# A change to a kernel

A Trainium2 kernel in Tile. Each change is traced through the code before it is run; then its result is given, and at the end why.

## The inputs

From the reference program:

~~~python
D_MODEL = 1024
BATCH = 1
SEQ = 512
DEPTH = 2
N_MIXERS = 4
N_MEM = 256
EPS = 1e-6
NEG = -1e30
D_FF = ((8 * D_MODEL // 3 + 255) // 256) * 256
POOL_WINDOWS = (2, 4, 8, 16)
POOL_GROUP = D_MODEL // len(POOL_WINDOWS)
NSA_HEADS = 16
NSA_KV_HEADS = 4
NSA_HEAD_DIM = D_MODEL // NSA_HEADS
NSA_CMP_BLOCK = 32
NSA_CMP_STRIDE = 16
NSA_SEL_BLOCK = 64
NSA_N_SELECT = 16
NSA_WINDOW = 512
NSA_CMP_HIDDEN = 4 * NSA_HEAD_DIM
NSA_Q_BLOCK = 64
NSA_KV_WIDTH = NSA_KV_HEADS * NSA_HEAD_DIM
NSA_FORCE = 1e4
NSA_IN_WIDTH = D_MODEL + 6 * NSA_KV_WIDTH + 3 * NSA_HEADS
GLA_HEADS = 4
GLA_DK = D_MODEL // 2 // GLA_HEADS
GLA_DV = D_MODEL // GLA_HEADS
GLA_GATE_RANK = 16
GLA_TAU = 16.0
GLA_CHUNK = 64
GLA_IN_WIDTH = 2 * GLA_HEADS * GLA_DK + 2 * GLA_HEADS * GLA_DV + GLA_GATE_RANK
CONV_WIDTH = 31
XATTN_HEADS = 4
XATTN_HEAD_DIM = D_MODEL // XATTN_HEADS
kernel_name = "hybrid_pool_nsa_gla_conv_macaron"
F32 = jnp.float32
~~~

The reference program's inputs, by name, type and shape:

~~~text
x: float32 [1, 512, 1024]
mem: float32 [1, 256, 1024]
ffn1_norm: float32 [2, 1024]
ffn1_w_in: float32 [2, 1024, 5632]
ffn1_w_out: float32 [2, 2816, 1024]
mix_norm: float32 [2, 1024]
xattn_norm: float32 [2, 1024]
mem_norm: float32 [2, 1024]
xattn_w_q: float32 [2, 1024, 1024]
xattn_w_kv: float32 [2, 1024, 2048]
xattn_w_o: float32 [2, 1024, 1024]
ffn2_norm: float32 [2, 1024]
ffn2_w_in: float32 [2, 1024, 5632]
ffn2_w_out: float32 [2, 2816, 1024]
pool_w: float32 [1, 4, 256, 256]
pool_b: float32 [1, 1024]
pool_scale: float32 [1, 1024]
nsa_w_in: float32 [1, 1024, 2608]
nsa_cmp_pos: float32 [1, 2, 32, 64]
nsa_cmp_w1: float32 [1, 2, 2048, 256]
nsa_cmp_w2: float32 [1, 2, 256, 64]
nsa_w_o: float32 [1, 1024, 1024]
gla_w_in: float32 [0, 1024, 3088]
gla_w_gate_up: float32 [0, 16, 512]
gla_b_gate: float32 [0, 512]
gla_norm: float32 [0, 256]
gla_w_o: float32 [0, 1024, 1024]
conv_w_in: float32 [0, 1024, 2048]
conv_b_in: float32 [0, 2048]
conv_dw: float32 [0, 31, 1024]
conv_b_dw: float32 [0, 1024]
conv_ln_g: float32 [0, 1024]
conv_ln_b: float32 [0, 1024]
conv_w_out: float32 [0, 1024, 1024]
conv_b_out: float32 [0, 1024]
final_norm: float32 [1024]
~~~

## The kernel

This version passes the check below. Parts that the changes do not touch are left out, as marked.

~~~python
import numpy as np
import concourse.bass as bass
import concourse.tile as tile
from concourse import mybir
from concourse.masks import make_identity, make_causal_mask
F32 = mybir.dt.float32
F32R = mybir.dt.float32r
BF16 = mybir.dt.bfloat16
AF = mybir.ActivationFunctionType
ALU = mybir.AluOpType
AX = mybir.AxisListType
P = 128
D = 1024
S = 512
NMEM = 256
DK = D // P
DFF = 2816
FK = DFF // P
NT = S // P
# ... lines 20 to 22 left out
POOL_WINDOWS = (2, 4, 8, 16)
XH = 4
XDH = D // XH
NG = 4
NR = 4
DH = 64
KVW = NG * DH
NCMP = 31
CB = 32
HID = 256
COL_KC = D
COL_VC = D + KVW
COL_KS = D + 2 * KVW
COL_VS = D + 3 * KVW
COL_KW = D + 4 * KVW
COL_VW = D + 5 * KVW
# ... lines 39 to 44 stand in the diff
    for k in range(k0, k1):
        for name, c0 in outs:
            yield (name, k * P, c0, P)
def segs_dense(outs, k0=0, k1=DK):
# ... lines 49 to 60 left out
def segs_memk(l, hd):
    yield from segs_dense(cols(f"xattn_w_kv/{l}", hd * XDH, 2))
# ... lines 63 to 65 left out
            yield (f"xattn_w_kv/{l}", k * P, D + half * 512, 512)
def segs_xattn(l):
    q, o = cols(f"xattn_w_q/{l}", 0, DK), cols(f"xattn_w_o/{l}", 0, DK)
    yield from segs_first(q[:4], 0, DK)
# ... lines 70 to 77 stand in the diff
W_NSA = "nsa_w_in/0"
def segs_nsa_v(br):
    for k in range(DK):
        yield (W_NSA, k * P, COL_VW if br else COL_VS, KVW + 48 * br)
# ... lines 82 to 87 left out
def segs_nsa_k(g):
    yield from segs_dense([("nsa_w_k", g * P)])
def segs_nsa_q(g, c):
    yield from segs_dense(cols(W_NSA, g * 256 + c * P, 1))
# ... lines 92 to 105 stand in the diff
    yield from segs_dense(cols(W_NSA, COL_KC, 2))
    yield from segs_dense(cols(W_NSA, COL_VC, 2))
    yield from segs_nsa_v(1)
    yield from segs_nsa_w1(0)
    yield from segs_nsa_k(0)
    yield from segs_nsa_q(0, 0)
    yield from segs_nsa_w2(0)
    yield from segs_nsa_w1(1)
    yield from segs_nsa_q(0, 1)
    yield from segs_nsa_w2(1)
    for g in range(NG):
# ... lines 117 to 120 left out
    yield from segs_dense(cols("nsa_w_o/0", 0, DK), 6, 8)
def all_segs():
    for l in range(DEPTH):
        yield from segs_ffn("ffn1", l)
# ... lines 125 to 133 stand in the diff
        yield from segs_ffn("ffn2", l)
def plan():
    tiles, cur, n, off = [], [], 0, 0
    for s in all_segs():
# ... lines 138 to 140 left out
            cur, n = [], 0
        cur.append(s)
        n += s[3]
    tiles.append((cur, off, n))
# ... lines 145 to 151 stand in the diff
        self.pos = 0
        self.raw, self.hl = [], []
        self.use_pool = False
    def load(self, n):
        while len(self.raw) < min(n, len(TILES)):
            _, off, w = TILES[len(self.raw)]
            r = self.raw_pool.tile([P, WT], F32, name="wraw")
# ... lines 159 to 161 left out
    def split(self, n):
        while len(self.hl) < min(n, len(TILES)):
            self.load(len(self.hl) + self.RAW)
            t = len(self.hl)
            w = TILES[t][2]
            self.hl.append(self.hl_pool.tile([P, 2, WT], F32R, name="whl"))
# ... lines 168 to 172 left out
    def low(self, t):
        w, hl = TILES[t][2], self.hl[t]
        eng = self.nc.gpsimd if self.use_pool and t % 2 else self.nc.vector
        eng.tensor_sub(hl[:, 1, :w], self.raw[t][:, :w], hl[:, 0, :w].bitcast(F32))
    def take(self, *seg):
# ... lines 178 to 180 left out
        if j == 0:
            self.split(t + self.AHEAD + 1)
        self.pos += 1
        c = sum(s[3] for s in segs[:j])
        hl = self.hl[t]
        return hl[:, 0, c:c + seg[3]], hl[:, 1, c:c + seg[3]]
class Kernel:
# ... lines 188 to 202 left out
    def bank(self, name="ps"):
        return self.psum.tile([P, 512], F32, name=name, tag="ps")
# ... lines 205 to 212 left out
    def run(self):
        tc, nc = self.tc, self.nc
        pool = tc.tile_pool
        with pool(name="const", bufs=1) as const, pool(name="tmps", bufs=5) as self.tmps, \
                pool(name="small", bufs=4) as self.small, pool(name="bc", bufs=1) as self.bc, \
                pool(name="xg", bufs=DK) as self.xgp, \
                pool(name="raw", bufs=Stream.RAW) as rawp, pool(name="hl", bufs=Stream.HL) as hlp, \
                pool(name="psum", bufs=8, space=bass.MemoryType.PSUM) as self.psum:
            self.const = const
            self.ws = Stream(nc, self.wts, rawp, hlp)
            self.identf = const.tile([P, P], F32, name="identf")
            make_identity(nc, self.identf)
            self.ones = const.tile([P, 1], F32, name="ones")
            nc.gpsimd.memset(self.ones, 1.0)
            self.eps = const.tile([P, 1], F32, name="eps")
            nc.gpsimd.memset(self.eps, EPS)
            warm = const.tile([P, 1], F32, name="warm")
            nc.scalar.activation(warm, self.eps, AF.Silu)
            self.vecsb = const.tile([P, len(VECS) * DK], F32, name="vecsb")
            nc.scalar.dma_start(self.vecsb, self.vecs)
            self.x = [const.tile([P, S], F32, name=f"x{k}") for k in range(DK)]
            self.xg = [None] * DK
            for k in range(DK):
# ... lines 236 to 248 stand in the diff
            self.ffn("ffn2", 1, None, final=True)
            assert self.ws.pos == len(self.ws.where)
    def b2(self, name, dtype=F32R):
        return self.att.tile([P, S], dtype, name=name, tag="b2", bufs=self.n_b2)
    def b4(self, name):
        return self.att.tile([P, 2, S], F32R, name=name, tag="b4", bufs=4)
    def b8(self, name):
        return self.att.tile([P, 4 * S], F32R, name=name, tag="b8", bufs=3)
    def pair(self, name):
        return self.b2(name), self.b2(name)
    def gained(self, k, g):
        nc = self.nc
        t = self.xgp.tile([P, 2, S], F32R, name="xg")
        gc = self.vec(g, k)
        nc.scalar.activation(t[:, 0, :], self.x[k], AF.Copy, scale=gc)
        nc.vector.scalar_tensor_tensor(t[:, 1, :], self.x[k], gc, t[:, 0, :].bitcast(F32),
                                       op0=ALU.mult, op1=ALU.subtract)
        self.xg[k] = (t[:, 0, :], t[:, 1, :])
    def squared(self, k, eng=None):
        nc = self.nc
        if k == 0:
            self.sqsum = self.bc.tile([P, S], F32, name="sqsum")
            nc.scalar.activation(self.sqsum, self.x[k], AF.Square)
        else:
            sq = self.tmp("sq")
            nc.scalar.activation(sq, self.x[k], AF.Square)
            (eng or nc.vector).tensor_add(self.sqsum, self.sqsum, sq)
    def stage_x(self, k, g, eng=None):
# ... lines 277 to 280 left out
        self.squared(k, eng)
    def rms_cols(self, sums, nt, tag):
        nc = self.nc
        ps = self.bank("psn")
        for i in range(nt):
            for j, sq in enumerate(sums):
                nc.tensor.matmul(ps[:, i:i + 1], sq[:, i * P:(i + 1) * P], self.ones, start=j == 0,
                                 stop=j == len(sums) - 1)
        sd = self.small.tile([P, nt], F32, name="sd")
        nc.scalar.activation(sd, ps[:, :nt], AF.Sqrt, bias=self.eps, scale=1.0 / D)
        rcol = self.small.tile([P, nt], F32, name="rcol" + tag, bufs=1 if tag else 2)
        nc.vector.reciprocal(rcol, sd)
        return rcol
    def spread(self, rcol, nt):
        pb = self.bank("psb")
        for i in range(nt):
            self.nc.tensor.transpose(pb[:, i * P:(i + 1) * P], rcol[:, i:i + 1].to_broadcast([P, P]), self.identf)
        return pb[:, :nt * P]
    def norm_a(self):
        self.rcol = self.rms_cols([self.sqsum], NT, "")
    def norm_b(self):
        self.rbc = self.bc.tile([P, S], F32, name="rbc")
        self.nc.scalar.copy(self.rbc, self.spread(self.rcol, NT))
    def first(self, pss, outs, xs, k0=0, k1=DK, hooks=None):
        for k in range(k0, k1):
            if hooks and k in hooks:
                hooks[k]()
            for ps, (name, c0) in zip(pss, outs):
                self.mm3(ps, self.ws.take(name, k * P, c0, P), xs[k], k == 0, k == DK - 1)
    def dense_steps(self, ps, out, xs, k0=0, k1=DK):
        for k in range(k0, k1):
            w = self.ws.take(out[0], k * P, out[1], P)
# ... lines 313 to 319 stand in the diff
    def ffn(self, f, l, gnext, opening=False, mid=(), final=False):
        nc = self.nc
        mid = iter(mid)
        with self.tc.tile_pool(name="ht", bufs=FK, reuse_waits="tile") as htp:
            hT = []
            def act(psg, psu):
                g, u = self.tmp("g"), self.tmp("u")
                nc.vector.tensor_mul(g, psg, self.rbc)
                nc.scalar.activation(g, g, AF.Silu)
                nc.vector.tensor_mul(u, psu, self.rbc)
                nc.vector.tensor_mul(u, u, g)
                h = htp.tile([P, 2, S], F32R, name="hT")
                self.split((h[:, 0, :], h[:, 1, :]), u)
                hT.append((h[:, 0, :], h[:, 1, :]))
            outs = ffn_outs(f, l)
            pss = [self.bank("psf") for _ in range(4)]
            if opening:
                for k in range(2):
                    self.gained(k, f"{f}_norm/{l}")
                    self.ws.split(k + 1)
                hooks = {k: lambda k=k: self.gained(k + 2, f"{f}_norm/{l}") for k in range(DK - 2)}
                self.first(pss, outs[:4], self.xg, hooks=hooks)
                for k in range(DK):
                    self.squared(k)
            else:
                self.first(pss, outs[:4], self.xg, hooks={3: self.norm_a, 5: self.norm_b})
                act(*pss[:2])
                act(*pss[2:])
            for i in range(2, FK):
                psg, psu = self.bank("psg"), self.bank("psu")
                self.dense(psg, outs[2 * i], self.xg)
                if opening and i == 2:
                    self.norm_a()
                self.dense(psu, outs[2 * i + 1], self.xg)
                if opening and i == 2:
                    self.norm_b()
# ... lines 356 to 358 left out
            for m, out in enumerate(cols(f"{f}_w_out/{l}", 0, DK)):
                ps = self.bank("psy")
                self.dense(ps, out, hT, 0, FK)
                nc.vector.scalar_tensor_tensor(self.x[m], ps, 0.5, self.x[m], op0=ALU.mult, op1=ALU.add)
                if final:
                    self.stage_out(m)
                else:
                    self.stage_x(m, gnext)
                next(mid, None)
    def stage_out(self, k):
# ... lines 369 to 376 left out
        y = self.xgp.tile([P, S], F32, name="y", tag="xg")
        nc.scalar.activation(y, self.x[k], AF.Copy, scale=self.vec("final_norm", k))
        self.y.append(y)
        if k == DK - 1:
            row = self.spread(self.rms_cols([self.sqsum, sq], NT, ""), NT)
            rbc = self.bc.tile([P, S], F32, name="rbc")
            nc.scalar.copy(rbc, row)
            for j in range(DK):
                if j % 4 == 3:
                    nc.gpsimd.tensor_mul(self.y[j], self.y[j], rbc)
# ... lines 387 to 390 left out
    def mem_prep(self, l):
        nc = self.nc
        self.mg = []
        for k2 in range(DK // 2):
# ... lines 395 to 397 left out
            for b in range(2):
                gc = self.vec(f"mem_norm/{l}", 2 * k2 + b)
                nc.scalar.activation(t[:, 0, b, :], m[:, b, :], AF.Copy, scale=gc)
                nc.vector.scalar_tensor_tensor(t[:, 1, b, :], m[:, b, :], gc, t[:, 0, b, :].bitcast(F32),
                                               op0=ALU.mult, op1=ALU.subtract)
# ... lines 403 to 419 left out
    def mem_k(self, l, hd):
        nc = self.nc
        if hd == 0:
            self.kT = []
        if hd % 2 == 0:
            self.kpair = [self.b4("kT").rearrange("p h (c n) -> p h c n", n=NMEM) for _ in range(2)]
# ... lines 426 to 436 stand in the diff
        for half in range(2):
            ps = [self.bank("psv") for _ in range(2)]
            for k in range(DK):
                wv = self.ws.take(f"xattn_w_kv/{l}", k * P, D + half * 512, 512)
# ... lines 441 to 473 stand in the diff
        nc.vector.scalar_tensor_tensor(t[1], p, gc, t[0].bitcast(F32), op0=ALU.mult, op1=ALU.subtract)
# ... lines 475 to 514 stand in the diff
    def xattn(self, l, gnext):
        nc = self.nc
        q, oT, prs, pTs = [None] * DK, [], {}, {}
        rq = self.small.tile([P, NT], F32, name="rq", bufs=2)
        def norm():
            self.norm_a()
            nc.vector.tensor_scalar(rq, self.rcol, XDH ** -0.5, None, op0=ALU.mult)
# ... lines 522 to 525 left out
        def proj(c):
            ps = self.bank("psq")
            self.dense(ps, qouts[c], self.xg)
            qsplit(c, ps)
        def scores(hd):
            pr = []
            sums = self.small.tile([P, NT], F32, name="sums")
            for i2 in range(2):
                ps = self.bank("pss").rearrange("p (b n) -> p b n", b=2)
                for b in range(2):
                    i = 2 * i2 + b
                    for dc in range(2):
                        a = tuple(t[:, i * P:(i + 1) * P] for t in q[2 * hd + dc])
                        self.mm3(ps[:, b, :], a, tuple(t[:, dc, :] for t in self.kT[hd]), dc == 0, dc == 1)
                mx = self.small.tile([P, 2], F32, name="mx")
                nc.vector.tensor_reduce(mx, ps, axis=AX.X, op=ALU.max)
                nm = self.small.tile([P, 2], F32, name="nm")
                nc.vector.scalar_tensor_tensor(nm, mx, -1.0, rq[:, 2 * i2:2 * i2 + 2], op0=ALU.mult, op1=ALU.mult)
                p2 = self.b2("prx", F32).rearrange("p (b n) -> p b n", b=2)
                for b in range(2):
                    i = 2 * i2 + b
                    nc.scalar.activation(p2[:, b, :], ps[:, b, :], AF.Exp, bias=nm[:, b:b + 1],
                                         scale=rq[:, i:i + 1], accum_out=sums[:, i:i + 1])
                    pr.append(p2[:, b, :])
            prs[hd] = pr, sums
        def normalised(hd):
            pr, sums = prs[hd]
            nc.vector.reciprocal(sums, sums)
            for i in range(NT):
                nc.gpsimd.tensor_scalar(pr[i], pr[i], sums[:, i:i + 1], 1.0, op0=ALU.mult, op1=ALU.mult)
        def transposed(hd):
            pr = prs[hd][0]
            pT = self.b8("pTx").rearrange("p (k l n) -> p k l n", k=2, l=2)
            for kb in range(2):
                ps = self.bank("pst")
                for i in range(NT):
                    nc.tensor.transpose(ps[:, i * P:(i + 1) * P], pr[i][:, kb * P:(kb + 1) * P], self.identf)
                self.split((pT[:, kb, 0, :], pT[:, kb, 1, :]), ps)
            pTs[hd] = pT
        def values(hd):
            pT = pTs[hd]
            for dc in range(2):
                ps = self.bank("pso")
                c0 = (hd % 2) * 256 + dc * P
                for kb in range(2):
                    self.mm3(ps, tuple(t[:, c0:c0 + P] for t in self.v[kb][hd // 2]),
                             (pT[:, kb, 0, :], pT[:, kb, 1, :]), kb == 0, kb == 1)
                t = self.pair("ox")
                self.split(t, ps)
                oT.append(t)
# ... lines 576 to 612 left out
    def nsa(self, gnext):
        nc, small, att = self.nc, self.small, self.att
        xg = self.xg
        self.ws.use_pool = True
        rq = att.tile([P, NT], F32, name="rqn")
        def norm():
# ... lines 619 to 626 left out
        for r in range(NR):
            m = maskc[r * CB:(r + 1) * CB, :]
            nc.gpsimd.affine_select(out=m, in_=m, compare_op=ALU.is_ge, fill=NEG, base=-(CB - 1),
                                    pattern=[[1, S]], channel_multiplier=-(CB // 2))
        anyv = att.tile([P, 1], F32, name="anyv")
        nc.gpsimd.memset(anyv, 1.0)
        nc.gpsimd.affine_select(out=anyv, in_=anyv, compare_op=ALU.is_ge, fill=0.0, base=-(CB - 1),
                                pattern=[[0, 1]], channel_multiplier=1)
        bmask = att.tile([P, NR], F32, name="bmask")
        nc.gpsimd.memset(bmask, 1.0)
        nc.gpsimd.affine_select(out=bmask, in_=bmask, compare_op=ALU.is_ge, fill=0.0, base=0,
                                pattern=[[-CB, NR]], channel_multiplier=1)
        nc.gpsimd.affine_select(out=bmask, in_=bmask, compare_op=ALU.is_ge, fill=0.0, base=CB - 1,
                                pattern=[[CB, NR]], channel_multiplier=-1)
        pos = att.tile([P, 2, 32], F32, name="pos")
        nc.sync.dma_start(pos, self.posd)
        gt = att.tile([P, NT, 48], F32, name="gates")
# ... lines 644 to 648 left out
        def vproj(br, hooks):
            n = KVW + 48 * br
            ps = [self.bank("psv") for _ in range(NT)]
            for k in range(DK):
                if k in hooks:
                    hooks[k]()
                wv = self.ws.take(W_NSA, k * P, COL_VW if br else COL_VS, n)
                for i in range(NT):
                    self.mm3(ps[i][:, :n], tuple(t[:, i * P:(i + 1) * P] for t in xg[k]), wv, k == 0, k == DK - 1)
            for i in range(NT):
                rc = self.rcol[:, i:i + 1]
                pv = ps[i][:, :KVW].rearrange("p (g d) -> p g d", g=NG)
                t = self.b2("nv").rearrange("p (g d) -> p g d", g=NG)
                vh, vl = t[:, :, :DH], t[:, :, DH:]
                nc.scalar.activation(vh, pv, AF.Copy, scale=rc)
                nc.vector.scalar_tensor_tensor(vl, pv, rc, vh.bitcast(F32), op0=ALU.mult, op1=ALU.subtract)
                if br:
                    nc.scalar.activation(gt[:, i, :], ps[i][:, KVW:n], AF.Sigmoid, scale=rc)
                v[br].append(t)
        def blocks(kv):
            kc = [self.b8("kc").rearrange("p (c n) -> p c n", c=16) for _ in range(2)]
            for pr in range(2):
                ps = self.bank("psc")
                self.dense(ps, (W_NSA, (COL_VC if kv else COL_KC) + pr * P), xg)
                kf = self.tmp("kf")
                nc.vector.tensor_mul(kf, ps, self.rbc)
                for b in range(2):
                    g = 2 * pr + b
                    blk = self.tmp("blk")
                    nc.gpsimd.memset(blk, 0.0)
                    blk3 = blk.rearrange("p (c n) -> p c n", n=CB)
                    half = slice(b * 64, (b + 1) * 64)
                    src = kf[half].rearrange("p (n c q) -> p q c n", q=2, c=8)
                    for q in range(2):
                        for n0 in range(2):
                            nc.vector.tensor_add(
                                blk3[q * 64:(q + 1) * 64, n0 * 8:(n0 + 1) * 8, :NCMP], src[:, q, :, n0:n0 + NCMP],
                                pos[half, kv, n0 * 16 + q:(n0 + 1) * 16:2][:, :, None].to_broadcast([64, 8, NCMP]))
                    self.split([t[:, :, g * CB:(g + 1) * CB] for t in kc], blk3)
            return kc
        def hidden(kv, kc):
            ps = self.bank("psh")
            for c in range(16):
                w1 = self.ws.take("nsa_cmp_w1", kv * 2048 + c * P, 0, HID)
                self.mm3(ps[:, :HID], [t[:, c, :] for t in kc], w1, c == 0, c == 15)
            hid = self.tmp("hid")
            nc.scalar.activation(hid[:, :HID], ps[:, :HID], AF.Gelu_apprx_tanh)
            return hid
        def hidden_t(hid):
            pt = self.bank("pst")
            for c in range(2):
                nc.tensor.transpose(pt[:, c * P:(c + 1) * P], hid[:, c * P:(c + 1) * P], self.identf)
            return pt[:, :HID]
        def w2(kv):
            return [self.ws.take("nsa_cmp_w2", kv * 256 + c * P, 0, P) for c in range(2)]
        def cmp_k_hidden(hid):
            hT = self.pair("hidT")
            self.split([t[:, :HID] for t in hT], hidden_t(hid))
            return hT
        def cmp_k(hT):
            ps = self.bank("psk")
            for c, w in enumerate(w2(0)):
                self.mm3(ps[:, :P], w, [t[:, c * P:(c + 1) * P] for t in hT], c == 0, c == 1)
            for g in range(NG):
                self.split([kcz[g][:, hl, ZC:ZC + CB] for hl in range(2)], ps[:, g * CB:(g + 1) * CB])
        vz = []
        def cmp_v_hidden(hid):
            hR = [self.b8("hR").rearrange("p (u m) -> p u m", m=P)[:, :2 * NG, :] for _ in range(2)]
            src = hidden_t(hid).rearrange("p (u n) -> p u n", n=CB)[:, :, None, :].to_broadcast([P, 2 * NG, NR, CB])
            self.split([t.rearrange("p u (r n) -> p u r n", n=CB) for t in hR], src)
            return hR
        def cmp_v(hR, w):
            w = [[t[:, None, :].to_broadcast([P, 2, P]) for t in wc] for wc in w]
            for g2 in range(2):
                ps = self.bank("psv").rearrange("p (g a n) -> p g a n", g=2, a=2)
                for b in range(2):
                    for c in range(2):
                        self.mm3(ps[:, b], [t[:, c * NG + 2 * g2 + b, :] for t in hR], w[c], c == 0, c == 1)
                for b in range(2):
                    vm = self.tmp("vm").rearrange("p (r d) -> p r d", r=NR * 2)[:, :NR, :]
                    nc.vector.tensor_mul(vm, ps[:, b, 0, None, :DH].to_broadcast([P, NR, DH]),
                                         bmask[:, :, None].to_broadcast([P, NR, DH]))
# ... lines 731 to 734 left out
        def kproj(g):
            ps = self.bank("psk")
            yield from self.dense_steps(ps, ("nsa_w_k", g * P), xg)
            kf = self.tmp("kf")
            nc.vector.tensor_mul(kf, ps, self.rbc)
            t = [self.b4("kst") for _ in range(2)]
            for br in range(2):
                src = kf[br * 64:(br + 1) * 64]
# ... lines 743 to 748 stand in the diff
                yield from self.dense_steps(ps, (W_NSA, g * 256 + c * P), xg)
                for b in range(2):
# ... lines 751 to 756 stand in the diff
                yield from self.dense_steps(ps, out, oT, k0, k1)
# ... lines 758 to 793 stand in the diff
            for r in range(NR):
                kk = kcz[g][:, :, ZC - r * CB:ZC - r * CB + P]
                for hl in range(2):
                    nc.tensor.matmul(ps, kk[:, hl], qst[g, r], start=False, stop=r == NR - 1 and hl == 1)
            t = self.tmp("sc")
            nc.scalar.copy(t, ps)
            return t
        def cmp_softmax(sc):
            ps = self.bank("psc")
            for i in range(NT):
                nc.tensor.transpose(ps[:, i * P:(i + 1) * P], sc[:, i * P:(i + 1) * P], self.identf)
            mx = small.tile([P, NT * NR], F32, name="mxc", bufs=2)
            p3 = ps.rearrange("p (u n) -> p u n", n=CB)
            nc.vector.tensor_reduce(mx, p3, axis=AX.X, op=ALU.max)
            t = self.tmp("pc")
            t3 = t.rearrange("p (u n) -> p u n", n=CB)
            nc.vector.tensor_sub(t3, p3, mx[:, :, None].to_broadcast([P, NT * NR, CB]))
            for i in range(NT):
                nc.scalar.activation(t[:, i * P:(i + 1) * P], t[:, i * P:(i + 1) * P], AF.Exp, scale=rq[:, i:i + 1])
            return t
        def cmp_normalised(g, t):
            t3 = t.rearrange("p (u n) -> p u n", n=CB)
            sm = small.tile([P, NT * NR], F32, name="smc", bufs=2)
            nc.vector.tensor_reduce(sm, t3, axis=AX.X, op=ALU.add)
            nc.vector.reciprocal(sm, sm)
            sm4 = sm.rearrange("p (i r) -> p i r", i=NT)
            nc.vector.tensor_mul(sm4, sm4, gt[:, :, g * 12:(g + 1) * 12:3])
            nc.vector.tensor_mul(t3, t3, sm[:, :, None].to_broadcast([P, NT * NR, CB]))
        def cmp_transposed(t):
            pt = self.bank("pst")
            for i in range(NT):
                nc.tensor.transpose(pt[:, i * P:(i + 1) * P], t[:, i * P:(i + 1) * P], self.identf)
            pT = self.pair("pTc")
            self.split(pT, pt)
            return pT
        def softmax(g, r, i):
            nk = (i + 1) * P
            if i < 2:
                both = self.bank("pss").rearrange("p (b n) -> p b n", b=2)
                ps = [both[:, 0], both[:, 1]]
                p2 = self.b2("pr", F32).rearrange("p (b n) -> p b n", b=2)
                pr = [p2[:, 0], p2[:, 1]]
            else:
                ps = [self.bank("pss") for _ in range(2)]
                pr = [self.b2("pr", F32) for _ in range(2)]
            mx = small.tile([P, 2], F32, name="mxn")
            sums = small.tile([P, 2], F32, name="smn")
# ... lines 841 to 852 left out
            nc.vector.tensor_scalar(mx, mx, rq[:, i:i + 1], -1.0, op0=ALU.mult, op1=ALU.mult)
            for br in range(2):
                nc.scalar.activation(pr[br][:, :nk], ps[br][:, :nk], AF.Exp, bias=mx[:, br:br + 1],
                                     scale=rq[:, i:i + 1], accum_out=sums[:, br:br + 1])
            return pr, sums
        def normalised(g, r, i, pr, sums):
            nk = (i + 1) * P
            h = g * NR + r
            nc.vector.reciprocal(sums, sums)
            for br in range(2):
                nc.gpsimd.tensor_scalar(pr[br][:, :nk], pr[br][:, :nk], sums[:, br:br + 1],
                                        gt[:, i, h * 3 + 1 + br:h * 3 + 2 + br], op0=ALU.mult, op1=ALU.mult)
        def transposed(i, pr, pT):
            for br in range(2):
                pt = self.bank("pst")
                for j in range(i + 1):
                    nc.tensor.transpose(pt[:, j * P:(j + 1) * P], pr[br][:, j * P:(j + 1) * P], self.identf)
                src = pt[:, :(i + 1) * P].rearrange("p (j n) -> p j n", n=P)
                c0 = (i % 2) * P
                self.split([pT[br][:, hl, :i + 1, c0:c0 + P] for hl in range(2)], src)
        def values(g, r, i2, pTc, pT, ps):
            c0 = i2 * 256
            for hl in range(2):
                nc.tensor.matmul(ps[:, c0:c0 + 256], vz[g][:, r, :], pTc[hl][:, c0:c0 + 256], start=hl == 0, stop=False)
            for br in range(2):
                for j in range(2 * i2 + 2):
                    for hl in range(2):
                        nc.tensor.matmul(ps[:, c0:c0 + 256], v[br][j][:, g, :], pT[br][:, hl, j, :],
                                         start=False, stop=br == 1 and j == 2 * i2 + 1 and hl == 1)
        of = [None]
        def output(g, r, ps):
            h = g * NR + r
            b = h % 2
            if b == 0:
                of[0] = self.tmp("of")
            lo = self.tmp("lo")
            nc.scalar.copy(lo[0:64], ps[64:P])
            nc.vector.tensor_add(of[0][b * 64:(b + 1) * 64], ps[0:64], lo[0:64])
            if b:
# ... lines 892 to 951 stand in the diff
def pack(inputs):
    mats = {}
    for n in ("ffn1_w_in", "ffn1_w_out", "ffn2_w_in", "ffn2_w_out", "xattn_w_q", "xattn_w_kv", "xattn_w_o",
              "nsa_w_in", "nsa_w_o"):
# ... lines 956 to 960 left out
    mats["nsa_w_k"] = np.concatenate([wk[:, c + g * DH:c + (g + 1) * DH] for g in range(NG) for c in (COL_KS, COL_KW)],
                                     axis=1)
    mats["nsa_cmp_w1"] = np.asarray(inputs["nsa_cmp_w1"])[0].reshape(2 * 2048, HID)
    w2 = np.asarray(inputs["nsa_cmp_w2"])[0].reshape(2 * HID, DH)
    mats["nsa_cmp_w2"] = np.concatenate([w2, w2], axis=1)
# ... lines 966 to 973 left out
    for i, v in enumerate(VECS):
        name, _, l = v.partition("/")
# ... lines 976 to 979 left out
    xT = np.asarray(inputs["x"])[0].reshape(S, DK, P).transpose(2, 1, 0)
# ... lines 981 to 983 left out
def kernel(**inputs):
# ... lines 985 to 990 left out
    out = nc.dram_tensor("out", (P, DK, S), F32, kind="ExternalOutput").ap()
# ... lines 992 to 995 left out
    return np.ascontiguousarray(o.transpose(2, 1, 0).reshape(1, S, D))
~~~

## The check

Each version is built for the chip and then run in the instruction-level simulator with its race detector on. The run must end, and the outputs must be finite and agree with the reference within bounds. A version can fail by a data race, a semaphore race, a deadlock, NaN or inf, wrong values, a read of memory that it has not written, or a refusal by the build. The simulator fills memory that was never written with NaN and refuses most reads of bytes that still belong to an earlier tile. Tile gives a tile its slot at its first write; tiles of one tag take their slots in the order in which the code first writes them, while other ready work may be reordered; a deadlock over slots is found when the kernel is built.

## Change 1, to the kernel above

~~~diff
--- before.py
+++ after.py
@@ -39,6 +39,9 @@
 COL_GT = D + 6 * KVW
 WT = 512
 LAG = 2
+FILL = ([0, 0, 4, 8, 12, 15, 16, 17, 18, 20, 22, 24, 24, 24, 24, 24],
+        [2, 4, 6, 8, 10, 12, 14, 16, 18, 21, 24, 26, 28, 32, 36, 40],
+        [2, 4, 6, 8, 10, 12, 14, 16, 18, 21, 24, 26, 28, 32, 36, 40])
 VECS = ["ffn1_norm/0", "ffn1_norm/1", "mix_norm/0", "mix_norm/1", "xattn_norm/0", "xattn_norm/1",
         "mem_norm/0", "mem_norm/1", "ffn2_norm/0", "ffn2_norm/1", "pool_b/0", "pool_scale/0", "final_norm"]
 def segs_first(outs, k0, k1):
@@ -70,8 +73,8 @@
     yield from segs_dense(q[4:])
     yield from segs_first(o[:4], 0, DK)
     yield from segs_dense(o[4:])
-def segs_pool(gs):
-    for g in gs:
+def segs_pool():
+    for g in range(4):
         for m in range(2):
             for k in range(2):
                 yield ("pool_w", g * 256 + k * P, m * P, P)
@@ -92,14 +95,13 @@
 def segs_nsa_fill(g):
     if g < NG - 1:
         yield from segs_nsa_k(g + 1)
+        yield from segs_nsa_q(g + 1, 0)
+        yield from segs_nsa_q(g + 1, 1)
     else:
         yield from segs_memk(1, 0)
     if g > 0:
         yield from segs_dense(cols("nsa_w_o/0", 0, DK), 2 * g - 2, 2 * g)
-    if g < NG - 1:
-        yield from segs_nsa_q(g + 1, 0)
-        yield from segs_nsa_q(g + 1, 1)
-    else:
+    if g == NG - 1:
         yield from segs_memk(1, 1)
 def segs_nsa():
     yield from segs_nsa_v(0)
@@ -125,9 +127,8 @@
         if l == 0:
             for hd in range(XH):
                 yield from segs_memk(0, hd)
-            yield from segs_pool((0, 1))
             yield from segs_memv(0)
-            yield from segs_pool((2, 3))
+            yield from segs_pool()
         else:
             yield from segs_nsa()
         yield from segs_xattn(l)
@@ -145,7 +146,7 @@
     return tiles, off + P * n
 TILES, WTOTAL = plan()
 class Stream:
-    RAW, HL, AHEAD = 5, 5, 3
+    RAW, HL, AHEAD = 4, 5, 3
     def __init__(self, nc, dram, raw_pool, hl_pool):
         self.nc, self.dram, self.raw_pool, self.hl_pool = nc, dram, raw_pool, hl_pool
         self.where = [(t, j) for t, (segs, _, _) in enumerate(TILES) for j in range(len(segs))]
@@ -236,13 +237,13 @@
                 nc.sync.dma_start(self.x[k], self.xT[:, k, :])
                 self.ws.load(min(k + 1, Stream.RAW))
             self.ffn("ffn1", 0, None, opening=True, mid=self.mem_prep(0))
-            self.n_b2 = 32
+            self.n_b2 = 28
             with pool(name="att0", bufs=1, reuse_waits="tile") as self.att:
                 self.mem_and_pool("xattn_norm/0")
                 self.xattn(0, "ffn2_norm/0")
             self.ffn("ffn2", 0, "ffn1_norm/1")
             self.ffn("ffn1", 1, "mix_norm/1")
-            self.n_b2 = 34
+            self.n_b2 = 35
             with pool(name="att1", bufs=1, reuse_waits="tile") as self.att:
                 self.nsa("xattn_norm/1")
                 self.xattn(1, "ffn2_norm/1")
@@ -313,7 +314,6 @@
             self.mm3(ps, w, xs[k], k == k0, k == k1 - 1)
             if k < k1 - 1:
                 yield
-        yield
     def dense(self, ps, out, xs, k0=0, k1=DK):
         for _ in self.dense_steps(ps, out, xs, k0, k1):
             pass
@@ -426,11 +426,14 @@
         ps = self.bank("psk")
         for c, out in enumerate(cols(f"xattn_w_kv/{l}", hd * XDH, 2)):
             yield from self.dense_steps(ps[:, c * NMEM:(c + 1) * NMEM], out, self.mg)
+            if c == 0:
+                yield
         kf = self.tmp("kf").rearrange("p (c n) -> p c n", n=NMEM)
         nc.vector.tensor_mul(kf, ps.rearrange("p (c n) -> p c n", n=NMEM),
                              self.mbc[:, None, :].to_broadcast([P, 2, NMEM]))
         self.kT.append(tuple(t[:, hd % 2] for t in self.kpair))
         self.split(self.kT[hd], kf)
+        yield
     def mem_v(self, l):
         nc = self.nc
         self.v = [[], []]
@@ -441,33 +444,40 @@
                 for kt in range(2):
                     a = tuple(t[:, kt * P:(kt + 1) * P] for t in self.mg[k])
                     self.mm3(ps[kt], a, wv, k == 0, k == DK - 1)
+                if k < DK - 1:
+                    yield
             for kt in range(2):
                 v = self.pair("v")
                 mc = self.mcol[:, kt:kt + 1]
                 nc.scalar.activation(v[0], ps[kt], AF.Copy, scale=mc)
                 nc.vector.scalar_tensor_tensor(v[1], ps[kt], mc, v[0].bitcast(F32), op0=ALU.mult, op1=ALU.subtract)
                 self.v[kt].append(v)
-    def pool_prep(self, k, rc):
+            yield
+    PAD = 16
+    def pool_sums(self, k):
         nc, att = self.nc, self.att
-        PAD = 16
-        W = PAD + S
+        W = self.PAD + S
         win = POOL_WINDOWS[k // 2]
         eng = nc.gpsimd if win > 4 else nc.vector
-        h = att.tile([P, W], F32, name="hp", bufs=3)
-        nc.gpsimd.memset(h[:, :PAD], 0.0)
-        eng.tensor_mul(h[:, PAD:], self.x[k], self.rbc)
+        h = att.tile([P, W], F32, name="hp", bufs=4)
+        nc.gpsimd.memset(h[:, :self.PAD], 0.0)
+        eng.tensor_mul(h[:, self.PAD:], self.x[k], self.rbc)
         s, d = h, 1
         while d < win:
-            s2 = att.tile([P, W], F32, name="hs", tag="b8", bufs=3)
+            s2 = att.tile([P, W], F32, name="hs", bufs=4)
             lo = 2 * d - 1
             eng.tensor_add(s2[:, lo:], s[:, lo:], s[:, lo - d:W - d])
             s, d = s2, 2 * d
+        return h[:, self.PAD:], s[:, self.PAD:]
+    def pool_means(self, k, h, s, rc):
+        nc = self.nc
+        win = POOL_WINDOWS[k // 2]
         p = self.tmp("pp")
-        nc.vector.scalar_tensor_tensor(p, s[:, PAD:], 1.0 / win, h[:, PAD:], op0=ALU.mult, op1=ALU.subtract)
+        nc.vector.scalar_tensor_tensor(p, s, 1.0 / win, h, op0=ALU.mult, op1=ALU.subtract)
         n = win - 1
-        fx = self.small.tile([P, PAD], F32, name="fx")
-        nc.vector.tensor_mul(fx[:, :n], s[:, PAD:PAD + n], rc[:, :n])
-        nc.vector.tensor_sub(p[:, :n], fx[:, :n], h[:, PAD:PAD + n])
+        fx = self.small.tile([P, self.PAD], F32, name="fx")
+        nc.vector.tensor_mul(fx[:, :n], s[:, :n], rc[:, :n])
+        nc.vector.tensor_sub(p[:, :n], fx[:, :n], h[:, :n])
         t = self.pair("pm")
         gc = self.vec("mix_norm/0", k)
         nc.scalar.activation(t[0], p, AF.Copy, scale=gc)
@@ -475,40 +485,38 @@
         return t
     def mem_and_pool(self, gnext):
         nc = self.nc
-        self.ws.use_pool = False
-        rc = self.const.tile([P, 16], F32, name="rc")
-        nc.gpsimd.iota(rc, pattern=[[1, 16]], base=1, channel_multiplier=0, allow_small_or_imprecise_dtypes=True)
+        rc = self.const.tile([P, self.PAD], F32, name="rc")
+        nc.gpsimd.iota(rc, pattern=[[1, self.PAD]], base=1, channel_multiplier=0,
+                       allow_small_or_imprecise_dtypes=True)
         nc.vector.reciprocal(rc, rc)
         bs = self.const.tile([P, DK], F32, name="bs")
         nc.vector.tensor_mul(bs, self.vecs_of("pool_b/0"), self.vecs_of("pool_scale/0"))
-        prep = {}
+        sums, prep = {}, {}
+        def means(k):
+            prep[k] = self.pool_means(k, *sums.pop(k), rc)
+            nc.scalar.activation(self.x[k], self.x[k], AF.Identity, bias=bs[:, k:k + 1])
+        def near(k):
+            sums[k] = self.pool_sums(k)
+            means(k)
+        def far(k):
+            sums[k] = self.pool_sums(k)
+        hooks = {16: [self.norm_a], 22: [self.norm_b, lambda: far(4), lambda: far(5), lambda: near(0)],
+                 32: [lambda: near(1), lambda: far(6)], 42: [lambda: means(4), lambda: far(7)], 48: [lambda: near(2)],
+                 58: [lambda: means(5)], 65: [lambda: near(3)], 68: [lambda: means(6)], 73: [lambda: means(7)]}
+        steps = [self.mem_k(0, hd) for hd in range(XH)] + [self.mem_v(0)]
         n = 0
-        order = [0, 4, 1, 5, 2, 6, 3, 7]
-        for hd in range(XH):
-            for _ in self.mem_k(0, hd):
+        for st in steps:
+            for _ in st:
                 n += 1
-                if n == 16:
-                    self.norm_a()
-                elif n == 22:
-                    self.norm_b()
-                elif n >= 24 and n % 5 == 4 and order:
-                    k = order.pop(0)
-                    prep[k] = self.pool_prep(k, rc)
-        for k in order:
-            prep[k] = self.pool_prep(k, rc)
-        self.pool_mixer((0, 1), prep, bs, gnext)
-        self.mem_v(0)
-        self.pool_mixer((2, 3), prep, bs, gnext)
-    def pool_mixer(self, gs, prep, bs, gnext):
-        nc = self.nc
-        for g in gs:
+                for fn in hooks.get(n, ()):
+                    fn()
+        for g in range(4):
             for m in range(2):
                 ps = self.bank("psp")
                 for k in range(2):
                     w = self.ws.take("pool_w", g * 256 + k * P, m * P, P)
                     self.mm3(ps, w, prep[2 * g + k], k == 0, k == 1)
                 c = 2 * g + m
-                nc.scalar.activation(self.x[c], self.x[c], AF.Identity, bias=bs[:, c:c + 1])
                 nc.vector.scalar_tensor_tensor(self.x[c], ps, self.vec("pool_scale/0", c), self.x[c],
                                                op0=ALU.mult, op1=ALU.add)
                 self.stage_x(c, gnext, nc.gpsimd if c < 6 else None)
@@ -743,6 +751,7 @@
                 for r0 in (0, 64):
                     self.split([a[r0:r0 + 64, br, :] for a in t], src)
             kst[g] = t
+            yield
         def qproj(g, cs=(0, 1)):
             for c in cs:
                 ps = self.bank("psq")
@@ -751,6 +760,7 @@
                     t = self.b2("qst")
                     self.split((t[b * 64:(b + 1) * 64], t[(1 - b) * 64:(2 - b) * 64]), ps[b * 64:(b + 1) * 64])
                     qst[g, 2 * c + b] = t
+                yield
         def wo(k0, k1, last):
             for m, out in enumerate(cols("nsa_w_o/0", 0, DK)):
                 ps = self.bank("psy")
@@ -758,36 +768,19 @@
                 nc.vector.tensor_add(self.x[m], self.x[m], ps)
                 if last:
                     self.stage_x(m, gnext)
+                yield
         def fill(g):
             if g < NG - 1:
                 yield from kproj(g + 1)
+                yield from qproj(g + 1)
             else:
                 for _ in self.mem_prep(1):
                     pass
                 yield from self.mem_k(1, 0)
             if g > 0:
                 yield from wo(2 * g - 2, 2 * g, False)
-            if g < NG - 1:
-                yield from qproj(g + 1)
-            else:
+            if g == NG - 1:
                 yield from self.mem_k(1, 1)
-        vproj(0, {3: norm, 6: self.norm_b})
-        kc = blocks(0)
-        kc2 = blocks(1)
-        vproj(1, {})
-        nc.vector.tensor_mul(gt[:, 0, 0:48:3], gt[:, 0, 0:48:3], anyv.to_broadcast([P, 16]))
-        hid = hidden(0, kc)
-        for _ in kproj(0):
-            pass
-        hT = cmp_k_hidden(hid)
-        for _ in qproj(0, (0,)):
-            pass
-        cmp_k(hT)
-        hid = hidden(1, kc2)
-        for _ in qproj(0, (1,)):
-            pass
-        w2v = w2(1)
-        hR = cmp_v_hidden(hid)
         def cmp_scores(g):
             ps = self.bank("psc")
             nc.tensor.matmul(ps, identb, maskc, start=True, stop=False)
@@ -892,60 +885,96 @@
                 oT[h // 2] = self.pair("oT")
                 self.split(oT[h // 2], of[0])
         units = [(g, r, i) for g in range(NG) for r in range(NR) for i in range(NT)]
-        pr, pTc, pso = {}, {}, {}
+        pr, pTc, pso, pT, cmps = {}, {}, {}, [], {}
+        def begin(u):
+            if 0 <= u - 1 < len(units):
+                normalised(*units[u - 1], *pr[u - 1])
+            if u < len(units):
+                pr[u] = softmax(*units[u])
+        def before(u):
+            g, r, i = units[u - LAG]
+            transposed(i, pr.pop(u - LAG)[0], pT[i // 2])
+        def after(u):
+            g, r, i = units[u - LAG]
+            if i == 0:
+                pso[g, r] = self.bank("pso")
+            halves = {1: () if u - LAG == 1 else (0,), 3: (0, 1) if u - LAG == 3 else (1,)}.get(i, ())
+            for i2 in halves:
+                values(g, r, i2, pTc[g], pT[i2], pso[g, r])
+            if i == NT - 1:
+                output(g, r, pso[g, r])
+        def cmp_step(g, n):
+            if n == 0:
+                cmps[g] = cmp_scores(g)
+            elif n == 1:
+                cmps[g] = cmp_softmax(cmps[g])
+            elif n == 2:
+                cmp_normalised(g, cmps[g])
+            elif n == 3:
+                pTc[g] = cmp_transposed(cmps[g])
+        vproj(0, {3: norm, 6: self.norm_b})
+        kc = blocks(0)
+        kc2 = blocks(1)
+        vproj(1, {})
+        nc.vector.tensor_mul(gt[:, 0, 0:48:3], gt[:, 0, 0:48:3], anyv.to_broadcast([P, 16]))
+        hid = hidden(0, kc)
+        for _ in kproj(0):
+            pass
+        hT = cmp_k_hidden(hid)
+        for _ in qproj(0, (0,)):
+            pass
+        cmp_k(hT)
+        begin(0)
+        hid = hidden(1, kc2)
+        begin(1)
+        for _ in qproj(0, (1,)):
+            pass
+        w2v = w2(1)
+        hR = cmp_v_hidden(hid)
         t = self.b8("pT0").rearrange("p (b l j n) -> p b l j n", b=2, l=2, j=2)
-        pT = [[t[:, 0], t[:, 1]],
-              [self.b8("pT1").rearrange("p (l j n) -> p l j n", l=2, j=NT) for _ in range(2)]]
+        pT += [[t[:, 0], t[:, 1]],
+               [self.b8("pT1").rearrange("p (l j n) -> p l j n", l=2, j=NT) for _ in range(2)]]
         for i2 in range(2):
             for br in range(2):
                 nc.gpsimd.memset(pT[i2][br][:, :, 2 * i2 + 1, :P].bitcast(F32), 0.0)
-        def before(u):
-            if 0 <= u - LAG < len(units):
-                g, r, i = units[u - LAG]
-                transposed(i, pr.pop(u - LAG)[0], pT[i // 2])
-            if 0 <= u - 1 < len(units):
-                normalised(*units[u - 1], *pr[u - 1])
-        def after(u):
-            if 0 <= u - LAG < len(units):
-                g, r, i = units[u - LAG]
-                if i == 0:
-                    pso[g, r] = self.bank("pso")
-                if i % 2 == 1:
-                    values(g, r, i // 2, pTc[g], pT[i // 2], pso[g, r])
-                if i == NT - 1:
-                    output(g, r, pso[g, r])
         for u, (g, r, i) in enumerate(units):
             j = r * NT + i
             if j == 0:
                 steps = fill(g)
                 n_fill = sum(1 for _ in segs_nsa_fill(g))
-            before(u)
-            pr[u] = softmax(g, r, i)
-            if j == 0:
-                tc_ = cmp_scores(g)
-            elif j == 1:
-                tc_ = cmp_softmax(tc_)
-                if g == 0:
+                done = 0
+            if u >= LAG:
+                before(u)
+            if u > 1:
+                begin(u)
+            if g == 0 and 2 <= u < 6:
+                cmp_step(0, u - 2)
+                if u == 3:
                     cmp_v(hR, w2v)
-            elif j == 2:
-                cmp_normalised(g, tc_)
-            elif j == 3:
-                pTc[g] = cmp_transposed(tc_)
-            for _ in range((j + 1) * n_fill // 16 - j * n_fill // 16):
+            if g < NG - 1 and j >= 12:
+                cmp_step(g + 1, j - 12)
+            upto = n_fill * (j + 1) // 16
+            if g < NG - 1:
+                upto = FILL[g][j]
+            for _ in range(upto - done):
                 next(steps)
+            done = upto
             if j == 15:
                 for _ in steps:
                     pass
-            after(u)
+            if u >= LAG:
+                after(u)
         steps = (s for hd in (2, 3) for s in self.mem_k(1, hd))
         for u in range(len(units), len(units) + LAG):
             before(u)
+            begin(u)
             for _ in range(32 // LAG):
                 next(steps)
             after(u)
         for _ in steps:
             pass
-        self.mem_v(1)
+        for _ in self.mem_v(1):
+            pass
         self.ws.use_pool = False
         for _ in wo(6, 8, True):
             pass
~~~

### Trace

1. Hunks in diff order.
 - `FILL`: three lists of 16 counts.
 - `segs_pool`, `segs_nsa_fill`, `all_segs`: order of the weight stream.
 - `RAW` 5 to 4; `n_b2` 32 to 28 in att0 and 34 to 35 in att1.
 - `dense_steps` loses its last `yield`; `mem_k`, `mem_v`, `kproj`, `qproj`, `wo` gain one.
 - `pool_prep` splits into `pool_sums` (tags hp and hs, 4 slots each; hs leaves tag b8) and `pool_means` (pp, fx, pm).
 - `mem_and_pool`: hooks keyed on a step count; the bias add on `self.x[k]` moves into `means`.
 - nsa: `begin`, `before`, `after`, `cmp_step`; setup code moves; softmax of units 0 and 1 runs earlier; `mem_v(1)` is iterated.

2. Does the step count reach every hook? `mem_k` gives 7 yields, then one for `c == 0`, then 7, then the final one: 16 per head, so 64 for four heads. `mem_v` gives 7 plus 1 per half: 16. The total is 80, and the last hook is at 73. Every hook fires, and `prep` holds all of 0 to 7: `near` covers 0, 1, 2, 3, and `far` with `means` covers 4, 5, 6, 7.

3. Does the stream match the takes? Layer 0 now plans memk ×4, memv, pool 0 to 3. The code runs `mem_k` ×4, `mem_v`, then `for g in range(4)`. In nsa `fill`, the order is kproj, qproj, wo for g < 3 and memk, wo, memk for g = 3; `segs_nsa_fill` has the same. Fill sizes: g=0 is 8+16=24, and `FILL[0]` ends at 24; g=1 and 2 are 24+16=40, and those lists end at 40; `wo` yields 1+1 for each of 8 outputs, 16. The counts agree.

4. Is the moved bias add safe? `means(k)` changes `self.x[k]` only after `pool_sums(k)` has read it into `h`, and the later mixer adds `ps * pool_scale` to the same `self.x[c]`. Sum order differs only in time. Tile tracks the read and the write on the tile, so the value is the same.

5. Slots of hp, 4 of them. The order is 4, 5, 0 (n=22), 1, 6 (n=32), 7 (n=42), 2 (n=48), 3 (n=65). Held across hooks are h4, h5; then h6; then `means(4)` lets h4 go before h7. At n=48 the held ones are h5, h6, h7, and h2 makes four. At n=65, h6 and h7 are held with h3. Four slots are enough.

6. Slots of hs, also 4. Each pass of `while d < win` writes a new tile that reads the previous one, so a chain needs two tiles at once while it runs. `POOL_WINDOWS[k // 2]` gives 2 for k=0,1; 4 for k=2,3; 8 for k=4,5; 16 for k=6,7.
 - n=22: far(4) leaves s4. far(5) needs s4 plus two, 3. near(0) needs s4, s5 plus one, 3.
 - n=32: near(1) needs 3. far(6) needs s4, s5 plus two, 4, and leaves s4, s5, s6.
 - n=42: means(4) frees s4. far(7) needs s5, s6 plus two, 4, and leaves s5, s6, s7.
 - n=48: near(2) has win 4, so two passes: d=1 writes a, d=2 writes b from a. Needed: s5, s6, s7, a, b. That is 5 against 4 slots.

7. Can b get a slot by reordering? a is read by `eng.tensor_add(s2[:, lo:], s[:, lo:], s[:, lo - d:W - d])`, the very write of b, so a cannot leave first. s5 is read last in `means(5)` (n=58), s6 at n=68, s7 at n=73, all later in the code. Could `means(5)` run ahead of b? It reads s5 in two places, one of which is `nc.vector.tensor_mul(fx[:, :n], s[:, :n], rc[:, :n])`. That writes an fx tile. The fx tile of `means(2)` precedes it in the same tag, and tiles of one tag are first written in code order. The fx write of `means(2)` reads b.

8. The chain is therefore closed: b waits for a release of s5, s6 or s7; s5's release waits for the fx write of `means(5)`; that write waits for the fx write of `means(2)`; and that one waits for b. s6 and s7 are released by `means(6)` and `means(7)`, whose fx tiles come later still. Spare fx slots do not help, since it is the order that binds. The body of `tmp` is left out, so whether pp adds a second tie is not known; fx is enough.

9. Does an engine choice or another slot free this? Step 6 counts tiles alone. The old code put hs in tag b8 with 3 slots, and there each `pool_prep` consumed its sum before the next k started, so at most two were live. Holding sums across hooks is what the new count must carry.

10. Space. att0 changes by −4×2048 (b2) + 2112 (hp) + 4×2112 (hs) = +2368 bytes, and RAW gives back 2048, so +320 per partition. att1 gains 2048 and loses 2048. Growth is small, so it likely fits; no sum is made here.

11. nsa edges. `begin(0)` runs softmax without normalising, since u−1 is −1; `begin(1)` normalises 0. `if u > 1: begin(u)` continues from 2, and the tail begins 64 and 65, normalising 63 and then nothing. `values` for g=0 first runs at u=5 in `after(5)`, and `pTc[0]` is set at u=5 by `cmp_step(0, 3)`, before `after`. `vz` is filled at u=3. `halves` for `u - LAG == 1` is empty, and at unit 3 both halves run. For g ≥ 1, `pTc` is set at j=15 of the previous group. No further fault shows there.

12. Weighing. The hs shortage at `near(2)` holds on every schedule, as the tie is by data and tag order, and it is met while the build allocates slots, before any simulated access. The forecast is a deadlock over the hs slots, found by the build.

Verdict before the run: it deadlocks (chance of passing: 5 in 100).

### Result

The version deadlocked.

~~~text
DeadlockException: Deadlock detected!
Tile hp_3216 (needed by I-3217, InstMemset from kernel.py::463) is waiting for a slot of tag 'hp' (without tag= or offset=, a tile's tag is its name) of pool 'att0' (bufs=4); all of that tag's slots are held by hp_2913, hp_2996, hp_3065, hp_3103.
Tile hs_3108 (needed by I-3109, InstTensorTensor from kernel.py::469) is waiting for a slot of tag 'hs' (without tag= or offset=, a tile's tag is its name) of pool 'att0' (bufs=4); all of that tag's slots are held by hs_2920, hs_3005, hs_3074, hs_3106.
Tile whl_3537 (needed by I-3538, InstTensorCopy from kernel.py::169) is waiting for a slot of tag 'whl' (without tag= or offset=, a tile's tag is its name) of pool 'hl' (bufs=5); all of that tag's slots are held by whl_3408, whl_3419, whl_3439, whl_3471, whl_3504.
Tile wraw_3572 (needed by I-3573, InstDMACopy from kernel.py::160) is waiting for a slot of tag 'wraw' (without tag= or offset=, a tile's tag is its name) of pool 'raw' (bufs=4); all of that tag's slots are held by wraw_3437, wraw_3469, wraw_3502, wraw_3535.
If the tiles on a line above must be live at the same time, raise bufs= for their tag or give some of them another tag.
  line 1021, in kernel: with tile.TileContext(nc) as tc:
~~~

## Trying a fix

Steps 6 to 8 found it: `hs_3108` is b of `near(2)`, and `hs_2920`, `hs_3005`, `hs_3074` and `hs_3106` are s5, s6, s7 and a. `hp_3216`, h3, waits behind it. `means(5)` must come first; reordering hooks needs no extra slot.

~~~diff
--- before.py
+++ after.py
@@ -502,6 +502,6 @@
             sums[k] = self.pool_sums(k)
         hooks = {16: [self.norm_a], 22: [self.norm_b, lambda: far(4), lambda: far(5), lambda: near(0)],
-                 32: [lambda: near(1), lambda: far(6)], 42: [lambda: means(4), lambda: far(7)], 48: [lambda: near(2)],
-                 58: [lambda: means(5)], 65: [lambda: near(3)], 68: [lambda: means(6)], 73: [lambda: means(7)]}
+                 32: [lambda: near(1), lambda: far(6)], 42: [lambda: means(4), lambda: far(7)], 48: [lambda: means(5)],
+                 58: [lambda: near(2)], 65: [lambda: near(3)], 68: [lambda: means(6)], 73: [lambda: means(7)]}
         steps = [self.mem_k(0, hd) for hd in range(XH)] + [self.mem_v(0)]
         n = 0
~~~

With `means(5)` at 48, s5 and h5 leave first. `near(2)` at 58 then needs s6, s7, a and b, four hs slots; `near(3)` at 65 needs four as well. hp peaks at four, at 32. No space is added. The pm and v tiles make 24 of 28 b2 slots. The risk is a hidden fault in xattn, partly left out, with 28 b2 slots, or in the reordered nsa code; a pass is more likely. Chance of passing: 77 in 100.

The patched version passed the check.

The pass confirms that running `means(5)` before `near(2)` closes the shortage; the patched version was not run on a chip. It cures the fault for the check, with no added slot. It gives up ten counts of slack between `far(5)` and `means(5)`, and starts `near(2)` ten counts later. The forecast's "hp peaks at four, at 32" is high: in code order `means(1)` ends h1 before `far(6)`, so three. Its "`means(5)` must come first" is too strict: by the same count `near(2)` placed after `means(4)` and before `far(7)` needs s5, s6, a and b, four hs slots, though that order was not run.

## Why change 1 failed

The deciding rule is the one that the check states: tiles of one tag are first written in the order of the code, so reordering cannot carry the fx write of `means(5)` past that of `means(2)`.

On a chip. The build stops while the instructions are being ordered, so no program exists and nothing reaches a chip.

The trace in hindsight. The forecast was right. Step 6 decided it, and steps 7 and 8 closed the cycle through fx. Step 5's count also holds, but the hp tag was full at `near(2)`: the wait of `near(3)` for an hp slot follows from the hs stall and is not a second shortage.

Step 11's "`vz` is filled at u=3" rests on left-out lines of `cmp_v`, and step 8 leaves the body of `tmp` open. Step 1 counts short: `mem_k` and `mem_v` each gain two `yield` statements, and step 2's count uses both. The patched version bears out that the nsa reordering and the space growth do not fail this check.

To carry over. When a change splits producing a tile from its last use, count at each hook the tiles still held plus every tile the next chain needs at once, against the tag's slots. Then check whether a data dependence or another tag's write order keeps the releasing reads behind the blocked tile.
